# A change to a kernel

A Trainium2 kernel in raw Bass. Each change is traced through the code before it is run; then its result is given, and at the end why.

## The inputs

From the reference program:

~~~python
D_MODEL = 1024
BATCH = 1
SEQ = 1024
DEPTH = 2
CTX_LEN = 256
GRID_W = 64
N_MIXERS = 2
NA_HEADS = 16
NA_HEAD_DIM = D_MODEL // NA_HEADS
NA_WIN_ROWS = 8
NA_WIN_COLS = 16
DIFF_HEADS = 8
DIFF_HEAD_DIM = D_MODEL // (2 * DIFF_HEADS)
ROPE_THETA = 10000.0
Q_BLOCK = 128
N_EXPERTS = 16
N_GROUPS = 4
EXPERTS_PER_GROUP = N_EXPERTS // N_GROUPS
TOP_K = 2
D_EXPERT = 1024
N_MOD = 6
NORM_EPS = 1e-6
N_NA_LAYERS = (DEPTH + 1) // 2
N_DIFF_LAYERS = DEPTH // 2
kernel_name = "hybrid_natten_diffattn_grouped_moe_dit"
_drawn_inputs = setup_inputs
def setup_inputs(seed: int = 0) -> dict:
    key = jax.random.key(seed)
    ks = jax.random.split(key, 19)
    d = D_MODEL
    inv = d ** -0.5
    def normal(k, shape, std):
        return jax.random.normal(k, shape, jnp.float32) * std
    return {
        "x": normal(ks[0], (BATCH, SEQ, d), 1.0),
        "c": normal(ks[1], (BATCH, d), 1.0),
        "ctx": normal(ks[2], (BATCH, CTX_LEN, d), 1.0),
        "c_ctx": normal(ks[3], (d,), 1.0),
        "mod_w": normal(ks[4], (DEPTH, d, N_MOD * d), 0.5 * inv),
        "mod_b": normal(ks[5], (DEPTH, N_MOD * d), 0.02),
        "norm_mix": 1.0 + normal(ks[6], (DEPTH, d), 0.02),
        "norm_ffn": 1.0 + normal(ks[7], (DEPTH, d), 0.02),
        "w_qkv": normal(ks[8], (DEPTH, d, 3 * d), inv),
        "w_o": normal(ks[9], (DEPTH, d, d), inv),
        "na_rpb": normal(ks[10], (N_NA_LAYERS, NA_HEADS, 2 * NA_WIN_ROWS - 1, 2 * NA_WIN_COLS - 1), 0.1),
        "diff_lambda": normal(ks[11], (N_DIFF_LAYERS, 4, DIFF_HEAD_DIM), 0.1),
        "diff_subln": 1.0 + normal(ks[12], (N_DIFF_LAYERS, 2 * DIFF_HEAD_DIM), 0.02),
        "router_w": normal(ks[13], (d, N_EXPERTS), inv),
        "router_b": normal(ks[14], (N_EXPERTS,), 0.01),
        "expert_w_gate": normal(ks[15], (DEPTH, N_EXPERTS, d, D_EXPERT), inv),
        "expert_w_up": normal(ks[16], (DEPTH, N_EXPERTS, d, D_EXPERT), inv),
        "expert_w_down": normal(ks[17], (DEPTH, N_EXPERTS, D_EXPERT, d), D_EXPERT ** -0.5),
        "final_norm": 1.0 + normal(ks[18], (d,), 0.02),
    }
def setup_inputs(seed=0):
    import zlib
    import numpy as np
    out = dict(_drawn_inputs(seed))
    spreads = {}
    factors = {'norm_mix': 3.398, 'na_rpb': 4.908, 'diff_subln': 8.0, 'final_norm': 2.908}
    for name, (base, spread) in spreads.items():
        noise = np.random.default_rng([zlib.crc32(name.encode()), seed]).standard_normal(out[name].shape)
        drawn = base * np.exp(spread * noise) if base else spread * noise
        out[name] = jnp.asarray(drawn.astype(out[name].dtype))
    for name, factor in factors.items():
        out[name] = (out[name] * factor).astype(out[name].dtype)
    return out
~~~

## The kernel

This version passes the check below. Parts that the changes do not touch are left out, as marked.

~~~python
import math
from contextlib import ExitStack
from dataclasses import dataclass
import concourse.bass as bass
import numpy as np
from concourse import mybir
F32 = mybir.dt.float32
I32 = mybir.dt.int32
ACT = mybir.ActivationFunctionType
ALU = mybir.AluOpType
AX = mybir.AxisListType
P = 128
# ... lines 13 to 17 left out
NTOK = SEQ + CTX
GRID_W = 64
HALF = 512
NMOD = 6
NE, NG, EPG = 16, 4, 4
# ... lines 23 to 37 left out
FIXED = NE - 1
FIRST = (FIXED, 7)
REST = (P, NARROW)
RANKS = (tuple(range(FIXED)), (0, 12, 1, 13, 2, 14, 3, 4, 9, 5, 10, 6, 11, 7, 8))
BEHIND = FIXED - FIRST[1]
ITEMS = tuple(tuple(r[n] for n in o) for r, o in zip(ROOMS, RANKS))
# ... lines 44 to 107 left out
class Steps:
    def __init__(self, eng, sem, base=0):
        self.eng, self.sem, self.base, self.n = eng, sem, base, 0
    def then(self, ins):
        ins.then_inc(self.sem, 1)
        self.n += 1
        self.eng.wait_ge(self.sem, self.base + self.n)
# ... lines 115 to 122 left out
def build(nc, a):
# ... lines 124 to 145 left out
    with top:
# ... lines 147 to 152 left out
        table = sb(top, "table", [P, 64], I32)
# ... lines 154 to 163 left out
        UNIT = 4 * HALF
# ... lines 165 to 240 left out
        EARLY = (("q", 0, 512), ("k", 0, 512), ("q", 512, 512), ("k", 512, 512))
# ... lines 242 to 389 left out
        def ffn_norm(l, rw, oT, wo, wo_in, wq, s_st, ring, p_in):
# ... lines 391 to 394 left out
            with ExitStack() as c:
# ... lines 396 to 414 left out
                s_rows, s_y, s_g, s_x, s_ss, s_rstd, s_sc, s_h, s_tr, s_eva, s_evd, s_rt, s_lp, s_rw, s_ps = (sem(c, n) for n in (
# ... lines 416 to 431 left out
                def _(sp):
# ... lines 433 to 445 left out
                    for q in range(AHEAD):
                        sp.wait_ge(s_y, 7 * PAIRS - (1 if q < 2 else 0))
                        load_piece(sp, l, ring, p_in, 0, q)
                @block.tensor
                def _(pe):
                    def product(n, left, right):
                        for k in range(HK):
                            m = nc.tensor.matmul(bank(n % 3), left[:, k, :], right[:, k, :], start=k == 0, stop=k == HK - 1)
                        m.then_inc(s_y, 1)
# ... lines 455 to 546 left out
                def _(act):
# ... lines 548 to 562 left out
                    for p in range(PAIRS):
                        A, B = 2 * p - 2, 2 * p - 1
                        act.wait_ge(s_y, 7 * p + 1)
# ... lines 566 to 586 left out
                def _(dve):
                    v = nc.vector
                    def out_sum(p, n):
                        A, B = 2 * p, 2 * p + 1
                        if p:
                            dve.wait_ge(s_y, 7 * (p - 1) + (4, 3, 5, 6)[n])
# ... lines 593 to 606 left out
                    def summed(p, i, dst, src):
                        dve.wait_ge(s_y, 7 * p + i + 1)
# ... lines 609 to 739 left out
        def neighbourhood(hT, oT, wo_in, wq, w_in):
            with ExitStack() as c:
# ... lines 742 to 758 left out
                NPIECE, RING = 4 * len(UNITS), 3
                ring = oT[:, 2 * NTOK:2 * NTOK + RING * UNIT].rearrange("p (s n) -> p s n", s=RING)
# ... lines 761 to 782 left out
                order = (1, 2, 3, 4, 5, 6, 0, LT - 1, LT, LT + 1)
                NS = len(order)
                N_INT, N_LAT = 6, LT
                chunks = (("q", 0, 512), ("q", 512, 512), ("q", 1024, 256), ("k", 0, 512), ("k", 512, 512), ("k", 1024, 256),
# ... lines 787 to 792 left out
                def table(i):
# ... lines 794 to 814 left out
                def _(sp):
# ... lines 816 to 834 left out
                    def load_half(n):
# ... lines 836 to 839 left out
                        sp.dma_start(ring[:, n % RING, :], src[:, n % 8, u * UNIT:(u + 1) * UNIT]).then_inc(h_in[n % RING], 16)
# ... lines 841 to 891 left out
                def _(pool):
# ... lines 893 to 898 left out
                    def tables(g, first):
                        pool.wait_ge(s_raw, (g + 1) * 96)
                        if not first:
                            pool.wait_ge(s_pre, g * 2 * NS - 2 * (NS - N_INT))
                        back = lambda h: bass.AP(raw[:, h, :].tensor, h * NEAR + P - 1, [[2 * NEAR, P], [P, 3], [-1, P]])
                        v = lambda z: z.rearrange("p (j n) -> p j n", j=3)
                        for h in range(2):
                            nc.gpsimd.tensor_tensor(v(tb[:, h, T_INT:T_INT + NEAR]), back(h), v(con[:, C_INT:C_P4]), ALU.add).then_inc(s_tab, 1)
                        if not first:
                            pool.wait_ge(s_pre, g * 2 * NS - 2 * (NS - N_LAT))
                        for h in range(2):
                            nc.gpsimd.tensor_tensor(v(tb[:, h, T_EDGE:T_EDGE + NEAR]), back(h),
                                                    con[:, C_EDGE:C_INT].unsqueeze(1).to_broadcast([P, 3, P]), ALU.add).then_inc(s_tab, 1)
# ... lines 912 to 1122 left out
                def _(dve):
# ... lines 1124 to 1172 left out
                    def output(g, i):
                        dve.wait_ge(s_o, g * NS + i + 1)
                        nc.vector.tensor_copy(oT[:, g * NTOK + order[i] * P:g * NTOK + (order[i] + 1) * P], O).then_inc(s_oT, 1)
# ... lines 1176 to 1274 left out
        def differential(hT, oT, wo_in, wq, w_in):
            with ExitStack() as c:
# ... lines 1277 to 1314 left out
                chunks = [*EARLY, ("k", 1024, 256), ("v", 1, 3), ("v", 4, 3), ("v", 7, 3)]
# ... lines 1316 to 1614 left out
                def _(dve):
# ... lines 1616 to 1644 left out
                    def rotate(g, par, r):
                        kind, c0, w = chunks[r]
# ... lines 1647 to 1731 left out
        def load_piece(sp, l, ring, p_in, e, q):
            part = lambda n: a[n].rearrange("l e d f -> (l e d) f")[bass.ds((e + l * NE) * D, D), :].rearrange("(k p) f -> p k f", p=P)
            if q < 4:
                sp.dma_start(ring[q][:, :, 0:256], part("expert_w_gate")[:, :, q * 256:(q + 1) * 256]).then_inc(p_in[q], 16)
                sp.dma_start(ring[q][:, :, 256:512], part("expert_w_up")[:, :, q * 256:(q + 1) * 256]).then_inc(p_in[q], 16)
            else:
                sp.dma_start(ring[q][:, :, :], part("expert_w_down")[:, :, (q - 4) * HALF:(q - 3) * HALF]).then_inc(p_in[q], 16)
        def experts(l, ring, p_in, token, gate, xg, s_xg, h_in, wq, w_in, done_with):
            FB = D // P
            CM = ROOM_MAX
            F = FIRST[l]
            LASTB = BLOCKS0[l][FIXED - 1]
            NB = -(-CM // P)
            def fixed(j):
                if isinstance(j, Behind):
                    return F + j.k
                return j if isinstance(j, int) and j < F else None
            room = lambda j: REST[l] if fixed(j) is None else ITEMS[l][fixed(j)]
            slot = lambda j: j * P + (SLOT0[l][FIXED] - F * P) if fixed(j) is None else SLOT0[l][fixed(j)]
            narrow = lambda j: room(j) == NARROW
            middle = lambda j: room(j) == MIDDLE
# ... lines 1753 to 1755 left out
            first_block = lambda j: j + (BLOCKS0[l][FIXED] - F) if fixed(j) is None else BLOCKS0[l][fixed(j)]
            rows_of = lambda m: [(n * P, min(m, (n + 1) * P)) for n in range(-(-m // P))]
            blocks = lambda j: rows_of(room(j))
            rounds = lambda m: KD // 2 if m <= 256 else KD
            per_round = lambda j: KD // rounds(room(j))
            by_rows = lambda j: room(j) <= P
            def before(amounts, rest):
                total = [sum(amounts[:n]) for n in range(FIXED + 1)]
                def at(j):
                    if isinstance(j, Behind):
                        return j.n * rest + (total[F + j.k] - F * rest)
                    return total[j] if isinstance(j, int) and j <= F else j * rest + (total[F] - F * rest)
                return at
            ahead = lambda amounts, rest: [rest if n == F else m for n, m in enumerate(amounts)]
# ... lines 1770 to 1773 left out
            OLD = F if REST[l] == NARROW else 0
# ... lines 1775 to 1780 left out
            with ExitStack() as c:
# ... lines 1782 to 1788 left out
                s_ix, s_own, s_part, s_xt, s_xT, s_gu, s_sg, s_a, s_y, s_yT, s_yt, s_yr, s_st, s_go = (sem(c, n) for n in (
# ... lines 1790 to 1801 left out
                if l == 1:
                    at_z = rows[:, 2, HALF:HALF + 4]
                    at_zi = slots[:, LT:NT, :].rearrange("p t i -> p (t i)")
                    flat = lambda q, r: ring[q].rearrange("p k f -> p (k f)")[:, r * D:(r + 1) * D]
# ... lines 1806 to 1821 left out
                NB_ALL = NBLOCKS[l]
                B0, C0 = len(blocks(0)), room(0)
                yr_flat = yr[:, :, :].rearrange("p b d -> p (b d)")
# ... lines 1825 to 1832 stand in the diff
                row_marks = r("at_row", 2 * T * P)
                wide = r("wide", 9 * W)
                sc, sel, msel, oh1, oh2, ohs, cum, pos, t16 = (wide[:, n * W:(n + 1) * W] for n in range(9))
                cmpt = wide[:, W:W + 64 * NE]
                hi, lo, g4a, g4b, gw = (r(n, T * NG * 2) for n in ("hi", "lo", "g4a", "g4b", "gw"))
                t1, gt = r("t1", T), r("gt", T * 2)
                PAD = 8
                earlier = r("first_earlier", 3 * (PAD + T)).rearrange("p (n t) -> p n t", n=3)
# ... lines 1841 to 1857 stand in the diff
                s_md, s_pos0, s_row0, s_rowc = (sem(c, n) for n in ("mod_rows_in", "rt_first_ranked", "rt_first_along", "rt_first_copied"))
                TWICE, FOURFOLD = bank(7, 0, NB_ALL), bank(7, NB_ALL, 2 * NB_ALL)
# ... lines 1860 to 1866 stand in the diff
                xtb = lambda r, head=False: bank(r % 4 if head else (0, 1, 6, 7)[r % 4])
                rowb = (6, 7, 3)
                count = lambda eng: eng.value_load(nitem[0:1, 0:1], min_val=F + 1, max_val=F + RESTS[l])
                @block.vector
                def _(dve):
                    if OLD:
                        dve.sem_inc(s_hid, 2 * OLD)
                    ch = Steps(dve, s_ch)
# ... lines 1875 to 1894 left out
                    TIN, GIN = cend[:, 0:T].unsqueeze(2), cbuf[:, 0:T].unsqueeze(2)
# ... lines 1896 to 1898 left out
                    CH_CHOSEN[0] = ch.n
# ... lines 1900 to 1902 left out
                    CH_EARLIER[0] = ch.n
# ... lines 1904 to 1935 left out
                    ch.then(v.tensor_tensor(tot[:, :], cum[:, (T - 1) * NE:], ohs[:, (T - 1) * NE:], ALU.add))
# ... lines 1937 to 1944 left out
                    def first_product(b):
                        dve.wait_ge(s_sg, b + 1)
                        v.tensor_tensor(aT[:, b, 0:C0], sg[:, b % 2, 0:C0], gub(0, b, 1), ALU.mult).then_inc(s_a, 1)
                    dve.wait_ge(s_cnt, 1)
                    total = bank(7, 256, 256 + NE)
# ... lines 1950 to 1952 left out
                    ch.then(v.scalar_tensor_tensor(out=key[:, :], in0=total, scalar=16.0, in1=con[:, C_KEY:C_ROOM], op0=ALU.mult, op1=ALU.add))
                    ch.then(v.tensor_tensor(c3, inner(key[:, :]), outer(key[:, :]), ALU.is_gt))
                    ch.then(v.tensor_reduce(rank[:, :], c3, AX.X, ALU.add))
                    iota = con[:, C_IOTA:C_IOTA + NE]
# ... lines 1957 to 1963 stand in the diff
                        ch.then(v.tensor_reduce(dst[:, :], c3, AX.X, ALU.add))
                    ch.then(v.tensor_tensor(tot[:, :], total, room_of[:, :], ALU.subtract))
                    ch.then(v.tensor_scalar(tot[:, :], tot[:, :], 1.0 / REST[l], 1.0, ALU.mult, ALU.add))
                    ch.then(v.tensor_tensor(c3, outer(tot[:, :]), inner(con[:, C_THR:C_IOTA]), ALU.is_gt))
                    ch.then(v.tensor_reduce(nch[:, :], c3, AX.X, ALU.add))
                    ch.then(v.scalar_tensor_tensor(out=nch[:, :], in0=rank[:, :], scalar=float(FIXED), in1=nch[:, :], op0=ALU.is_equal, op1=ALU.max))
                    ch.then(v.tensor_copy(cend[:, :], nch[:, :]))
                    src, dst = cend, cbuf
                    for k in (1, 2, 4, 8):
# ... lines 1973 to 1979 stand in the diff
                    ch.then(v.tensor_tensor(jump[:, :], base[:, :], slot0[:, :], ALU.subtract))
                    dve.wait_ge(s_pos, 1)
                    place = bank(6, 0, W).rearrange("p (t e) -> p t e", e=NE)
                    each = lambda z: bc(z[:, :].unsqueeze(1), [P, T, NE])
                    ch.then(v.tensor_tensor(TE(t16), place, each(room_of), ALU.is_ge))
                    ch.then(v.tensor_tensor(TE(t16), TE(t16), each(jump), ALU.mult))
                    ch.then(v.tensor_tensor(TE(pos), place, each(slot0), ALU.add))
# ... lines 1987 to 1990 left out
                    if REST[l] < P:
                        ch.then(v.tensor_scalar(past[:, :], slotf[:, :], -float(SLOT0[l][FIXED]), 0.0, ALU.add, ALU.max))
                        ch.then(v.tensor_scalar(past[:, :], past[:, :], 6, None, ALU.logical_shift_right))
                        ch.then(v.tensor_copy(pastf[:, :], past[:, :]))
                        ch.then(v.scalar_tensor_tensor(out=slotf[:, :], in0=pastf[:, :], scalar=float(P - NARROW), in1=slotf[:, :], op0=ALU.mult, op1=ALU.add))
                    for i in range(2):
                        ch.then(v.tensor_copy(slots[:, 0:T, i], slotf[:, i * T:(i + 1) * T]))
                    both = lambda z: z[:, 0:2 * T].rearrange("p (i t) -> p i t", i=2)
# ... lines 1999 to 2004 stand in the diff
                        ch.then(v.tensor_tensor(at_row[:, i * T:(i + 1) * T, :], bc(n2(row[:, i:i + 1, :]), [P, T, P]),
                                                bc(tok[:, NT:NT + P].unsqueeze(1), [P, T, P]), ALU.is_equal))
                        n = slice(i * T, (i + 1) * T)
# ... lines 2008 to 2011 left out
                        CH_BLK[i] = ch.n
                    def item_tables():
                        ch.then(v.tensor_scalar(nitem[:, :], src[:, NE - 1:NE], float(F), None, ALU.add))
# ... lines 2015 to 2021 stand in the diff
                            ch.then(v.tensor_copy(table[:, 64 - BEHIND:64], order[:, F:FIXED]))
                        CH_TABLE[0] = ch.n
                    def tables():
                        dve.wait_ge(s_inv, 1)
                        dve.wait_ge(s_xg, 16 * B0)
# ... lines 2027 to 2032 stand in the diff
                            dve.wait_ge(s_twice, 1)
                            ch.then(v.tensor_copy(gate[:, 1, :], TWICE))
                            ch.then(v.tensor_copy(gate[:, 2, :], FOURFOLD))
                        CH_END[0] = ch.n
                    def take_x(j):
                        m = per_round(j)
                        for r in range(KD // m):
                            dve.wait_ge(s_xt, turned(j) + r + 5)
                            nc.vector.tensor_copy(xT[:, r * m:(r + 1) * m, 0:room(j)],
                                                  xtb(r)[:, 0:m * 256 if m > 1 else room(j)].rearrange("p (k c) -> p k c", k=m)[:, :, 0:room(j)]).then_inc(s_xT, 1)
# ... lines 2043 to 2063 left out
                    def narrow_item(j):
# ... lines 2065 to 2078 left out
                        if not isinstance(j, int):
                            dve.wait_ge(s_own, j - (F - 1))
                        dve.wait_ge(s_st, OLD_ST + stored(j))
                        dve.wait_ge(s_y, j * 8 + 16)
# ... lines 2083 to 2100 left out
                    def middle_item(j):
# ... lines 2102 to 2121 left out
                        dve.wait_ge(s_y, j * 8 + 16)
# ... lines 2123 to 2130 left out
                    def behind_columns():
                        for r in range(4):
                            dve.wait_ge(s_bx, r + 1)
                            nc.vector.tensor_copy(xT[:, 2 * r:2 * r + 2, NARROW:NARROW + ITEMS[l][F]],
                                                  xtb(r)[:, 0:512].rearrange("p (k c) -> p k c", k=2)[:, :, 0:ITEMS[l][F]]).then_inc(s_bxT, 1)
# ... lines 2136 to 2138 left out
                    def last_item(z):
# ... lines 2140 to 2154 left out
                        def gated_rows(h):
                            dve.wait_ge(s_st, OLD_ST + stored(z))
                            dve.wait_ge(s_y, z * 8 + 4 * h + 12)
# ... lines 2158 to 2193 left out
                    def item(j):
# ... lines 2195 to 2198 left out
                        C = room(j)
                        if fixed(j) is None:
                            dve.wait_ge(s_yr, j * 2)
                            nc.vector.tensor_copy(own[:, 0:2 - l, :], gate[:, 0:2 - l, bass.ds(first_block(j), 1)]).then_inc(s_own, 1)
                        for b in range(FB):
# ... lines 2204 to 2217 stand in the diff
                        if l == 1 and isinstance(j, int) and j == F - 1:
                            behind_columns()
                        if final(j):
# ... lines 2221 to 2223 left out
                        if fixed(j) is None:
                            dve.wait_ge(s_own, j - (F - 1))
# ... lines 2226 to 2231 left out
                        for h in range(2):
                            if by_rows(j):
                                dve.wait_ge(s_y, j * 8 + 4 * h + 12)
# ... lines 2235 to 2241 left out
                    for j in range(F):
                        item(j)
                    n = count(dve)
                    with dve.Fori(F, n) as j:
# ... lines 2246 to 2253 left out
                def _(sp):
                    sp.wait_ge(s_xg, 16 * B0)
                    for v in range(2 - l):
# ... lines 2257 to 2273 stand in the diff
                                sp.wait_ge(s_gu, i * 8 + 2 * q + 2)
                            else:
                                sp.wait_ge(s_y, i * 8 + 4 * (q - 4) + 4)
                            load_piece(sp, l, ring, p_in, e, q)
# ... lines 2278 to 2281 left out
                    if l == 1:
                        for k in range(BEHIND):
                            i = Behind(n, k)
                            e = sp.value_load(table[0:1, 64 - BEHIND + k:65 - BEHIND + k], min_val=0, max_val=NE - 1)
                            for q in range(6):
                                if q < 4:
                                    sp.wait_ge(s_gu, i * 8 + 2 * q + 2)
                                else:
                                    sp.wait_ge(s_y, i * 8 + 4 * (q - 4) + 4)
                                load_piece(sp, l, ring, p_in, e, q)
# ... lines 2292 to 2295 left out
                def gather(pool, j):
# ... lines 2297 to 2299 left out
                    else:
                        nc.gpsimd.tensor_copy(idx[:, :], token[:, bass.ds(first_block(j), 1)]).then_inc(s_ix, 1)
                        pool.wait_ge(s_ix, j - F)
# ... lines 2303 to 2309 left out
                def _(pool):
# ... lines 2311 to 2320 left out
                    for j in range(1, F + 1):
# ... lines 2322 to 2330 left out
                    if l == 1:
                        for b, (r0, r1) in enumerate(rows_of(ITEMS[l][F])):
                            at = BLOCKS0[l][F] + b
                            nc.gpsimd.indirect_dma_start(out=xg[0:r1 - r0, 1 + b, :], out_offset=None, in_=h_dram,
                                                         in_offset=bass.IndirectOffsetOnAxis(token[0:r1 - r0, at:at + 1], 0)).then_inc(s_xb, 16)
                    pool.wait_ge(s_ch, CH_TABLE[0])
                    n = count(pool)
                    with pool.Fori(F, n) as j:
                        gather(pool, j + 1)
                    if l == 1:
# ... lines 2341 to 2349 left out
                        def pairs(t):
                            if freed[t]:
                                pool.wait_ge(s_gu, z * 8 + 8 + freed[t])
# ... lines 2353 to 2365 left out
                        for t in range(LT):
                            if t == 2:
                                pool.wait_ge(s_gu, z * 8 + 16)
# ... lines 2369 to 2384 left out
                def _(pe):
                    pe.wait_ge(s_ch, CH_CHOSEN[0])
# ... lines 2387 to 2389 left out
                    pe.wait_ge(s_ch, CH_EARLIER[0])
                    nc.tensor.matmul(bank(2, 0, T), con[:, C_ONE:C_ONE + P], earlier[:, 1, PAD - 1:PAD - 1 + T], start=False, stop=True).then_inc(s_pos0, 1)
                    for t in range(T):
                        if t in (0, T // 2):
                            pe.wait_ge(s_ch, CH_FIRST[t // (T // 2)])
# ... lines 2395 to 2400 left out
                    def ranked():
                        pe.wait_ge(s_ch, CH_OH[0])
                        nc.tensor.matmul(bank(6, 0, W), con[:, C_TRI:C_TRI + P], ohs[:, :], start=True, stop=False)
                        nc.tensor.matmul(bank(6, 0, W), con[:, C_ONE:C_ONE + P], cum[:, :], start=False, stop=True).then_inc(s_pos, 1)
                        nc.tensor.matmul(bank(7, 256, 256 + NE), con[:, C_ONE:C_ONE + P], tot[:, :], start=True, stop=True).then_inc(s_cnt, 1)
                    def inverted():
                        pe.wait_ge(s_idx0, B0)
                        for n in range(2 * T):
                            if n % T == 0:
                                pe.wait_ge(s_ch, CH_BLK[n // T])
# ... lines 2411 to 2419 left out
                    pe.sem_inc(s_gu, 8)
                    pe.sem_inc(s_y, 8)
# ... lines 2422 to 2447 left out
                    def narrow_item(j):
                        side = lambda h: slice(h * NARROW, (h + 1) * NARROW)
                        pe.wait_ge(s_xT, turned(j + 1))
                        for n in range(2):
                            for h in range(2):
                                pe.wait_ge(p_in[2 * n + h], j * 32 + 32)
                            for k in range(KD):
                                for h in range(2):
                                    m = nc.tensor.matmul(bank(2 * n)[side(h)], xT[:, k, 0:NARROW], ring[2 * n + h][:, k, :],
                                                         start=k == 0, stop=k == KD - 1)
                                    if k == KD - 1:
                                        m.then_inc(s_gu, 2)
# ... lines 2460 to 2463 left out
                        for h in range(2):
                            pe.wait_ge(p_in[4 + h], j * 16 + 16)
                        for f in range(FB):
                            if f in (0, 4):
                                pe.wait_ge(s_a, j * 8 + f + 4)
                            for h in range(2):
                                m = nc.tensor.matmul(bank(4)[side(h)], aT[:, f, 0:NARROW], ring[4 + h][:, f, :],
                                                     start=f == 0, stop=f == FB - 1)
                                if f == FB - 1:
                                    m.then_inc(s_y, 4)
                    def middle_item(j):
                        m = 2 * middles(j)
                        side = lambda h: slice(h * NARROW, (h + 1) * NARROW)
                        def halves_of(n):
                            for k in range(KD):
                                for h in range(2):
                                    i = nc.tensor.matmul(bank(2 * n)[side(h)], xT[:, k, 0:NARROW], ring[2 * n + h][:, k, :],
                                                         start=k == 0, stop=k == KD - 1)
                            return i
                        def quarters_of(n):
                            for k in range(KD):
                                for q in range(4):
                                    w = ring[2 * n + q // 2][:, k, :].rearrange("p (w f) -> p w f", w=2)[:, :, (q % 2) * P:(q % 2 + 1) * P]
# ... lines 2487 to 2496 left out
                        for n in range(2):
                            for h in range(2):
                                pe.wait_ge(p_in[2 * n + h], j * 32 + 32)
                            if n == 0:
                                halves_of(0).then_inc(s_gq, 1)
                                quarters_of(0).then_inc(s_gu, 4)
                            else:
                                quarters_of(1).then_inc(s_gq, 1)
                                halves_of(1).then_inc(s_gu, 4)
# ... lines 2506 to 2509 left out
                        for h in range(2):
                            pe.wait_ge(p_in[4 + h], j * 16 + 16)
                        for f in range(FB):
                            if f in (0, 4):
                                pe.wait_ge(s_a, j * 8 + f + 4)
                            for h in range(2):
                                nc.tensor.matmul(bank(4)[side(h)], aT[:, f, 0:NARROW], ring[4 + h][:, f, :], start=f == 0, stop=f == FB - 1)
                        for f in range(FB):
                            for q in range(4):
                                i = nc.tensor.matmul(bank(5, 0, 2 * P)[quarter(q)], aT[:, f, NARROW:MIDDLE],
                                                     ring[4 + q // 2][:, f, (q % 2) * 2 * P:(q % 2 + 1) * 2 * P], start=f == 0, stop=f == FB - 1)
                        i.then_inc(s_y, 8)
                    def behind_transposes():
                        pe.wait_ge(s_xb, 16 * len(rows_of(ITEMS[l][F])))
                        for r in range(4):
                            pe.wait_ge(s_xT, turned(F) + r + 1)
                            for b, (r0, r1) in enumerate(rows_of(ITEMS[l][F])):
# ... lines 2527 to 2534 left out
                    def last_item(z):
                        pe.wait_ge(s_xT, turned(z + 1))
                        for b in range(FB):
                            if b % 2 == 0:
                                pe.wait_ge(p_in[b // 2], z * 32 + 32)
                            if b >= 2:
                                pe.wait_ge(s_a, z * 8 + b - 1)
                            for w in range(2):
                                for k in range(KD):
                                    m = nc.tensor.matmul(bank((b % 2) * 2 + w, 0, P), ring[b // 2][:, k, w * 256 + (b % 2) * P:w * 256 + (b % 2 + 1) * P],
                                                         xT[:, k, 0:P], start=k == 0, stop=k == KD - 1)
                            m.then_inc(s_gu, 1)
                        pe.wait_ge(s_yr, z * 2)
                        for h in range(2):
                            pe.wait_ge(p_in[4 + h], z * 16 + 16)
                            for f in range(FB):
                                if h == 0:
                                    pe.wait_ge(s_a, z * 8 + f + 1)
                                m = nc.tensor.matmul(bank(4 + h), aT[:, f, 0:P], ring[4 + h][:, f, :], start=f == 0, stop=f == FB - 1)
                            m.then_inc(s_y, 4)
# ... lines 2555 to 2558 left out
                    def item(j):
# ... lines 2560 to 2563 left out
                        C = room(j)
                        pe.wait_ge(s_xT, turned(j + 1))
                        for b in range(FB):
                            if b % 2 == 0:
                                pe.wait_ge(p_in[b // 2], j * 32 + 32)
                            if b >= 2:
                                pe.wait_ge(s_a, j * 8 + b - 1)
                            if b == 1 and fixed(j) and fixed(j) != F and len(rows_of(ITEMS[l][fixed(j) - 1])) > 2:
                                pe.wait_ge(s_yr, j * 2)
                            for w in range(2):
                                for k in range(KD):
                                    m = nc.tensor.matmul(gub(j, b, w), ring[b // 2][:, k, w * 256 + (b % 2) * P:w * 256 + (b % 2 + 1) * P],
# ... lines 2576 to 2584 stand in the diff
                                    for q in range(4):
                                        m = nc.tensor.matmul(FOURFOLD[quarter(q), :], ident[:, NARROW:MIDDLE], gate[:, 0, :], start=True, stop=True)
                                    m.then_inc(s_twice, 1)
                        if isinstance(j, int) and j == 0:
                            pe.wait_ge(s_ch, CH_END[0])
                        transposes(j + 1)
                        if l == 1 and isinstance(j, int) and j == F - 1:
                            behind_transposes()
                        def back(d):
                            pe.wait_ge(s_yT, turned_back(j) + d + 1)
                            if d == 0:
                                pe.wait_ge(s_xT, turned(j + 2))
                                if l == 1 and isinstance(j, int) and j == F - 1:
# ... lines 2598 to 2610 left out
                        if by_rows(j):
                            for h in range(2):
                                pe.wait_ge(p_in[4 + h], j * 16 + 16)
                                for f in range(FB):
                                    m = nc.tensor.matmul(bank(4 + h)[0:C], aT[:, f, 0:C], ring[4 + h][:, f, :],
                                                         start=f == 0, stop=f == FB - 1)
                                m.then_inc(s_y, 4)
# ... lines 2618 to 2620 left out
                        for d in range(KD):
                            if d % 4 == 0:
                                pe.wait_ge(p_in[4 + d // 4], j * 16 + 16)
                            for f in range(FB):
                                m = nc.tensor.matmul(yb(j, d), ring[4 + d // 4][:, f, (d % 4) * P:(d % 4 + 1) * P], aT[:, f, 0:C],
                                                     start=f == 0, stop=f == FB - 1)
                            m.then_inc(s_y, 1)
# ... lines 2628 to 2632 left out
                    for j in range(F):
                        item(j)
                    n = count(pe)
                    with pe.Fori(F, n) as j:
# ... lines 2637 to 2642 left out
                def _(act):
# ... lines 2644 to 2649 left out
                    def narrow_item(j):
                        for n in range(2):
                            act.wait_ge(s_gu, j * 8 + 4 * n + 12)
# ... lines 2653 to 2657 left out
                    def middle_item(j):
# ... lines 2659 to 2665 left out
                        act.wait_ge(s_gu, j * 8 + 12)
# ... lines 2667 to 2669 left out
                        act.wait_ge(s_gu, j * 8 + 16)
# ... lines 2671 to 2678 left out
                    def item(j):
# ... lines 2680 to 2683 left out
                        C = room(j)
                        for b in range(FB):
                            act.wait_ge(s_gu, j * 8 + b + 9)
                            nc.scalar.activation(sg[:, b % 2, 0:C], gub(j, b, 0), ACT.Silu).then_inc(s_sg, 1)
                        for d in range(0 if by_rows(j) else KD):
                            act.wait_ge(s_y, j * 8 + d + 9)
# ... lines 2690 to 2694 left out
                    for q in range(KD // m):
                        act.wait_ge(s_xt, q + 5)
                        nc.scalar.activation(xT[:, q * m:(q + 1) * m, 0:room(0)],
                                             xtb(q, True)[:, 0:m * 256 if m > 1 else room(0)].rearrange("p (k c) -> p k c", k=m)[:, :, 0:room(0)], ACT.Copy).then_inc(s_xT, 1)
                    for j in range(F):
                        item(j)
                    act.wait_ge(s_ch, CH_TABLE[0])
                    n = count(act)
                    with act.Fori(F, n) as j:
                        item(j)
                    end = n
                    if l == 1:
                        end = Behind(n, BEHIND - 1)
                        for k in range(BEHIND - 1):
                            item(Behind(n, k))
                        def silu(b):
                            act.wait_ge(s_gu, end * 8 + b + 9)
# ... lines 2712 to 2723 left out
                    act.wait_ge(s_st, OLD_ST + stored(end))
# ... lines 2725 to 2735 left out
        arena = sb(top, "arena", [P, 2 * KD * NTOK + 3 * D])
# ... lines 2737 to 2743 left out
        for l in range(2):
            h_in = [sem(top, f"h_stored{l}{n}") for n in range(2)]
            p_in = [sem(top, f"piece_in{n}") for n in range(6)]
            with ExitStack() as c:
# ... lines 2748 to 2752 left out
                ffn_norm(l, rw, oT, hT, wo_in, wq, h_in, arena_pieces, p_in)
            done_with = [s for s in stage_sems if all(s is not kept for kept in (*h_in, *p_in))]
            stage_sems.clear()
            with ExitStack() as c:
                ring = [*arena_pieces, sb(c, "last_piece", [P, KD, HALF])[:, :, :]]
                token = sb(c, "slot_tokens", [P, NBLOCKS[l]], I32)
                gate = rows[:, 2, 0:(2 + l) * NBLOCKS[l]].rearrange("p (v n) -> p v n", v=2 + l)
                s_xg = sem(c, "x_gathered")
                experts(l, ring, p_in, token, gate, xg, s_xg, h_in, wq, w_group_in[1], done_with)
            done_with = [*h_in, *p_in, *stage_sems]
# ... lines 2763 to 2785 left out
~~~

## The check

Each version is built for the chip and then run in the instruction-level simulator with its race detector on. The run must end, and the outputs must be finite and agree with the reference within bounds. A version can fail by a data race, a semaphore race, a deadlock, NaN or inf, wrong values, a read of memory that it has not written, or a refusal by the build. The simulator fills memory that was never written with NaN and refuses most reads of bytes that still belong to an earlier tile.

## Change 1, to the kernel above

~~~diff
--- before.py
+++ after.py
@@ -1825,8 +1825,8 @@
                 work = [ring[5].rearrange("p k f -> p (k f)"), xg[:, 2, :], yT[:, :, :].rearrange("p n c -> p (n c)"), yr_flat[:, 0:(3 - l) * D]]
                 sizes = [KD * HALF, D, 2 * CM, (3 - l) * D]
                 taken = [0] * len(work)
-                def r(name, n):
-                    i = min(i for i in range(len(work)) if taken[i] + n <= sizes[i])
+                def r(name, n, kept=False):
+                    i = min(i for i in range(len(work)) if taken[i] + n <= sizes[i] and not (kept and i == 1))
                     taken[i] += n
                     return work[i][:, taken[i] - n:taken[i]]
                 at_blk = [r("at_block", 2 * T * NB_ALL).rearrange("p (n w b) -> p n w b", w=2, b=NB_ALL) for _ in range(2)]
@@ -1841,17 +1841,18 @@
                 chosen0 = earlier[:, 0, PAD:]
                 first_tokens = r("first_tokens", C0)[0:1, :]
                 rb = router_bias
-                tot, nch, cend, cbuf, base = (r(n, NE) for n in ("total", "chunks", "end", "endb", "base"))
+                tot, nch, base = (r(n, NE) for n in ("total", "chunks", "base"))
+                cend, cbuf = (r(n, NE, kept=True) for n in ("end", "endb"))
                 cmpb = r("compare", NE * 16)
-                key, rank, room_of, slot0, jump, order = (r(n, NE) for n in ("key", "rank", "room", "slot0", "jump", "order"))
-                tab = r("table", 64)
+                key, rank, room_of, slot0, jump = (r(n, NE) for n in ("key", "rank", "room", "slot0", "jump"))
+                order, tab = r("order", NE, kept=True), r("table", 64, kept=True)
                 slotf, pastf, first = r("slotf", T * 2), r("pastf", T * 2), r("first_place", T)
                 tok = r("tok", NT + P + ROOM0)
                 blkf, row = (r(n, 2 * T).rearrange("p (i t) -> p i t", i=2) for n in ("blockf", "row"))
                 at_row = row_marks.rearrange("p (n c) -> p n c", c=P)
                 at_first = row_marks[:, 0:T * C0].rearrange("p (t c) -> p t c", c=C0)
-                blk = table[:, 0:2 * T].rearrange("p (i t) -> p i t", i=2)
-                past = table[:, 2 * T:4 * T]
+                blk = table[:, NE:NE + 2 * T].rearrange("p (i t) -> p i t", i=2)
+                past = table[:, NE + 2 * T:NE + 4 * T]
                 s_sig, s_ch, s_cnt, s_pos, s_tok, s_inv, s_idx, s_inv0, s_idx0, s_twice = (sem(c, n) for n in (
                     "rt_sigmoid", "rt_chain", "rt_counted", "rt_ranked", "rt_tok_in", "rt_slots_inverted", "rt_tokens_taken",
                     "rt_first_inverted", "rt_first_taken", "rt_gates_twice"))
@@ -1860,7 +1861,7 @@
                 GX, TOK, GC = bank(5, 0, NB_ALL), bank(5, NB_ALL, 2 * NB_ALL), bank(4, 0, NB_ALL)
                 bc = lambda ap, shape: ap.to_broadcast(shape)
                 CH_OH, CH_BLK, CH_GATE, CH_FIRST, CH_END, CH_TABLE = [0], [0, 0], [0], [0, 0], [0], [0]
-                CH_CHOSEN, CH_EARLIER = [0], [0]
+                CH_CHOSEN, CH_EARLIER, CH_ORDER = [0], [0], [0]
                 block = c.enter_context(nc.Block())
                 gub = lambda j, b, w: bank((b % 2) * 2 + w, 0, room(j))
                 yb = lambda j, d: bank(4 + d % 2, 0, room(j))
@@ -1957,7 +1958,8 @@
                     ch.then(v.tensor_tensor(c3, inner(rank[:, :]), outer(con[:, C_RANK + l * NE:C_RANK + (l + 1) * NE]), ALU.is_equal))
                     ch.then(v.tensor_tensor(c3, c3, inner(iota), ALU.mult))
                     ch.then(v.tensor_reduce(order[:, :], c3, AX.X, ALU.add))
-                    first_product(0)
+                    ch.then(v.tensor_copy(table[:, 0:F], order[:, 0:F]))
+                    CH_ORDER[0] = ch.n
                     for dst, c0 in ((room_of, C_ROOM), (slot0, C_SLOT0)):
                         ch.then(v.tensor_tensor(c3, outer(rank[:, :]), inner(iota), ALU.is_equal))
                         ch.then(v.tensor_tensor(c3, c3, inner(con[:, c0 + l * NE:c0 + (l + 1) * NE]), ALU.mult))
@@ -1973,7 +1975,7 @@
                         ch.then(v.tensor_copy(dst[:, 0:k], src[:, 0:k]))
                         ch.then(v.tensor_tensor(dst[:, k:], src[:, k:], src[:, 0:NE - k], ALU.add))
                         src, dst = dst, src
-                    first_product(1)
+                    first_product(0)
                     ch.then(v.tensor_tensor(base[:, :], src[:, :], nch[:, :], ALU.subtract))
                     ch.then(v.tensor_scalar(base[:, :], base[:, :], float(REST[l]), float(SLOT0[l][FIXED]), ALU.mult, ALU.add))
                     ch.then(v.tensor_tensor(base[:, :], base[:, :], room_of[:, :], ALU.subtract))
@@ -1999,6 +2001,7 @@
                     ch.then(v.tensor_scalar(blk[:, :, :], slots[:, 0:T, :].rearrange("p t i -> p i t"), 7, None, ALU.logical_shift_right))
                     ch.then(v.tensor_copy(blkf[:, :, :], blk[:, :, :]))
                     ch.then(v.scalar_tensor_tensor(out=row[:, :, :], in0=blkf[:, :, :], scalar=-128.0, in1=both(slotf), op0=ALU.mult, op1=ALU.add))
+                    first_product(1)
                     n2 = lambda z: z.rearrange("p i t -> p (i t)").unsqueeze(2)
                     blks = con[:, C_IOTA:C_IOTA + NB_ALL] if NB_ALL <= 64 else tok[:, NT:NT + NB_ALL]
                     def marked(i):
@@ -2015,7 +2018,6 @@
                         i3 = cmpt[:, :].rearrange("p (i e) -> p i e", e=NE)
                         ch.then(v.tensor_tensor(i3, bc(con[:, C_IOTA:C_HALF].unsqueeze(2), [P, 64, NE]), bc(src[:, :].unsqueeze(1), [P, 64, NE]), ALU.is_ge))
                         ch.then(v.tensor_reduce(tab[:, :], i3, AX.X, ALU.add))
-                        ch.then(v.tensor_copy(table[:, 0:F], order[:, 0:F]))
                         END = F + RESTS[l] + 1
                         ch.then(v.tensor_scalar(table[:, F:END], tab[:, 0:END - F], float(NE - 1), None, ALU.min))
                         if F < FIXED:
@@ -2027,6 +2029,7 @@
                         v.tensor_copy(token[:, B0:], TOK[:, B0:]).then_inc(s_idx, 1)
                         ch.then(v.tensor_copy(gate[:, 0, :], GX))
                         CH_GATE[0] = ch.n
+                    def other_gates():
                         if l == 0:
                             ch.then(v.tensor_copy(gate[:, 1, :], GC))
                         else:
@@ -2204,14 +2207,15 @@
                             if isinstance(j, int) and j == 0:
                                 if b < 2:
                                     continue
-                                if b == 3:
+                                if b == 2:
                                     marked(0)
-                                elif b == 4:
+                                elif b == 3:
                                     marked(1)
                                 elif b == 5:
+                                    tables()
                                     item_tables()
                                 elif b == 6:
-                                    tables()
+                                    other_gates()
                             dve.wait_ge(s_sg, j * 8 + b + 1)
                             nc.vector.tensor_tensor(aT[:, b, 0:C], sg[:, b % 2, 0:C], gub(j, b, 1), ALU.mult).then_inc(s_a, 1)
                         take_x(j + 1)
@@ -2257,17 +2261,28 @@
                         sp.dma_start(rows[:, v, :], mods[l, v, 5 * D:6 * D].partition_broadcast(P)).then_inc(s_md, 16)
                     for q in range(AHEAD, 5):
                         load_piece(sp, l, ring, p_in, 0, q)
+                    sp.wait_ge(s_ch, CH_ORDER[0])
+                    e = sp.value_load(table[0:1, 1:2], min_val=0, max_val=NE - 1)
+                    for q in range(2):
+                        sp.wait_ge(s_gu, 8 + 2 * q + 2)
+                        load_piece(sp, l, ring, p_in, e, q)
                     sp.wait_ge(s_ch, CH_TABLE[0])
                     sp.wait_ge(s_inv, 1)
                     load_piece(sp, l, ring, p_in, 0, 5)
                     sp.wait_ge(s_xg, moved(2))
+                    for q in range(2, 6):
+                        if q < 4:
+                            sp.wait_ge(s_gu, 8 + 2 * q + 2)
+                        else:
+                            sp.wait_ge(s_y, 8 + 4 * (q - 4) + 4)
+                        load_piece(sp, l, ring, p_in, e, q)
                     if l == 0:
                         for n, r in enumerate((1, 0)):
                             for v in range(2):
                                 dst = norm_columns.rearrange("p (n k v) -> p n k v", n=2, v=2)[:, n, :, v]
                                 sp.dma_start(dst, mods[1, v, r * D:(r + 1) * D].rearrange("(k p) -> p k", p=P), allow_slow_non_contiguous=True).then_inc(s_cols, 16)
                     n = count(sp)
-                    with sp.Fori(1, n) as i:
+                    with sp.Fori(2, n) as i:
                         e = sp.value_load(table[0:1, bass.ds(i, 1)], min_val=0, max_val=NE - 1)
                         for q in range(6):
                             if q < 4:
@@ -2576,9 +2591,9 @@
                                                          xT[:, k, x0(j):x0(j) + C], start=k == 0, stop=k == KD - 1)
                             m.then_inc(s_gu, 1)
                             if isinstance(j, int) and j == 0:
-                                if b == 5:
+                                if b == 4:
                                     inverted()
-                                elif b == 6 and l == 1:
+                                elif b == 5 and l == 1:
                                     pe.wait_ge(s_ch, CH_GATE[0])
                                     for h in range(2):
                                         nc.tensor.matmul(TWICE[h * NARROW:(h + 1) * NARROW, :], ident[:, 0:NARROW], gate[:, 0, :], start=True, stop=True)
~~~

### Trace

1. The hunks, in order.
 - `r` gains `kept`, which bars work area 1 (`xg[:, 2, :]`).
 - `cend`, `cbuf`, `order` and `tab` are allocated with `kept=True`. `blk` moves to `table[:, 16:16+2T]` and `past` to `table[:, 16+2T:16+4T]`.
 - `CH_ORDER` is new.
 - `table[:, 0:F]` is written right after `order`; `first_product(0)` leaves that place.
 - `first_product(0)` replaces `first_product(1)` after the prefix sum.
 - `first_product(1)` now follows `row`.
 - The late copy into `table[:, 0:F]` goes.
 - `tables` is split: `other_gates` writes the later gate versions and `CH_END`.
 - DVE, item 0: `marked(0)` at b=2, `marked(1)` at b=3, `tables` then `item_tables` at b=5, `other_gates` at b=6.
 - SP: item 1's pieces 0 and 1 load early and 2 to 5 after `moved(2)`; the loop starts at 2.
 - PE: `inverted` at b=4, the TWICE/FOURFOLD products at b=5.

2. Allocation. Does `kept` leave any request without room? It bars 16+16+16+64 = 112 words per partition from area 1. The others are ring[5] with 8*512 = 4096 words, yT with 2*CM, and yr with 3072 or 2048. `NBLOCKS` and `ROOM_MAX` are in omitted lines, so the total cannot be formed. The shift is small and every `r` call after it may still use area 1.

3. `table` columns. F is 15 for l=0 and 7 for l=1, from `FIRST = (FIXED, 7)`. The new copy writes columns 0..14 or 0..6. `blk` covers 16..35 at T=10, or 16..31 at T=8; `past` ends at 56 or 48, inside 64. SP's `value_load(table[0:1, 1:2])` reads column 1 while DVE may write `blk`: disjoint. `item_tables` writes `table[:, F:END]` and, for l=1, the last BEHIND = 8 columns; the last readers of `blk` and `past` are earlier DVE steps, each closed by `ch.then`. Column 1 is not rewritten, because the late copy is removed.

4. Is `order` final when copied? `ch.then(v.tensor_reduce(order[:, :], c3, AX.X, ALU.add))` is its writer, and the step's own wait precedes the copy. `CH_ORDER[0] = ch.n` then includes the copy. SP's body is traced after DVE's, as with `CH_TABLE`, so it reads the filled value. The int32 copy has the operands of the old one.

5. SP's early loads. For q=0, `sp.wait_ge(s_gu, 8 + 2 * q + 2)` is 10. PE starts `s_gu` with `sem_inc(s_gu, 8)`, so 10 means blocks 0 and 1 of item 0 are complete, and these are the only readers of ring[0] (`ring[b // 2]`). For q=1 the value 12 means b=2 and b=3, the readers of ring[1]. Could the new increments meet item 0's wait `p_in[b // 2] >= 32`? No: PE passed that wait before the block whose completion SP awaits. Item 1 then brings the count to 64, which is `j * 32 + 32` at j=1.

6. Remaining pieces. q=2 and q=3 wait for 14 and 16. q=4 and q=5 wait for `s_y` 12 and 16, matching `i * 8 + 4 * (q - 4) + 4` at i=1. Item 0's piece 5 is still issued before item 1's piece 5. `sp.Fori(2, n)` skips exactly the item done by hand, and `count` gives n at least F+1, so the range is sound.

7. Does SP now block something it must feed? Before its new waits it has issued pieces up to 4, `range(AHEAD, 5)`. To reach `s_gu` 12, PE needs p_in[0], p_in[1], and `s_a` 2 for b=3. `s_a` 1 and 2 come from `first_product(0)` and `first_product(1)`, which wait `s_sg` 1 and 2, hence only PE blocks 0 and 1. Those need no `s_a`. Piece 5 is needed only in the down product. No cycle.

8. DVE and PE hand in hand. `first_product(0)` comes before `dve.wait_ge(s_pos, 1)`; `s_pos` is incremented ahead of `s_cnt` in `ranked`, and DVE has already passed `s_cnt`. PE b=2 needs `s_a` 1, b=3 needs 2, b=4 needs 3. DVE does `marked(0)`, aT 2, `marked(1)`, aT 3. PE after b=4 runs `inverted`, which waits `CH_BLK[0]` and `CH_BLK[1]`; both are set without waiting for b=4 or later. DVE aT 4 needs `s_sg` 5, from PE b=4. At b=5 DVE waits `s_inv`, given by `inverted` right after b=4. PE b=5 needs `s_a` 4, done. For l=1 PE then waits `CH_GATE`, reached inside `tables` before `item_tables`. DVE's `s_twice` wait is at b=6, after PE's b=5 work; aT 5 between them needs `s_sg` 6, from PE b=5, whose increment precedes the gate products. PE b=6 needs `s_a` 5. All close.

9. `marked(0)` is earlier and writes `row_marks`, which `at_first` shares. Can PE still be reading `at_first`? DVE has waited `s_sg` 2, so PE block 1 of item 0 is complete. The first inversion stands ahead of item 0 on PE: the gathered tokens feed `transposes` and xT. The Trainium skill (TensorE) states that MATMULs start and complete in program order. Its exact lines are partly omitted, but this dependence needs them first.

10. `item_tables` now follows `s_idx`, which can release Pool's gather for item 1 into xg. Which operands still matter? It reads `src`, `tab`, `order`, `con` and `cmpt`. After k = 1, 2, 4, 8 the swap leaves `src` as `cend`; both it and `cbuf` are kept out of area 1, as are `tab` and `order`. `cmpt` lies in `wide`, of 9*160 = 1440 or 9*128 = 1152 words; neither fits in area 1's 1024, so `min` cannot choose it. `nitem` and `table` are separate. The gather cannot reach these.

11. The other areas. ring[5] is filled only after `CH_TABLE` and `s_inv`, and `CH_TABLE` now follows both `tables` and `item_tables`; `other_gates` reads only PSUM and writes only gate. yT and yr receive item 0's down results, which need aT 7 on DVE, after `item_tables`. Neither is overtaken.

12. Consumers of the counters. `CH_END` is still above `CH_TABLE`, and PE waits on it before `transposes(1)`, thus before `count(pe)`. Pool, ACT and SP wait `CH_TABLE` before `count`. PE's gate reads wait `CH_GATE`.

13. PSUM. `inverted` writes banks 4 and 5 at b=4; item 0's gate/up uses banks 0 to 3. DVE reads bank 5 after `s_inv`. TWICE and FOURFOLD go to bank 7, whose `total` was last read before `marked`; PE is released by `CH_GATE`. DVE reads them after `s_twice`, and `transposes(1)`, which may write banks 6 and 7, waits `CH_END`. For l=0, GC in bank 4 is read in `other_gates`, and the down product needs `s_a` 8 behind it. No pair is unordered, so the skill's PSUM collision by bank and quadrant does not arise.

14. ACT's `sg[:, b % 2]` is overwritten for b only after `s_gu` b+9, hence after PE passed `s_a >= b - 1`, which is the read of b-2. Delaying the first products keeps this.

15. Weighing. No printed line yields a fault. The riskiest new access is `item_tables` reading scratch after the token release; it closes with `kept=True` on its small operands and with the size of `wide`. Next is SP's early reload of ring[0], closed by `s_gu` 10. What remains is the unseen scratch total and omitted lines. The forecast is that the version passes.

Verdict before the run: it passes the check (chance of passing: 87 in 100).

### Result

The version passed the check. It also gave the right result on a Trainium2 chip.

## Why change 1 passed

A near version failed with a data race:

~~~text
RaceCondition: Single-core race (core 0)
WRITE(arena) without proper synchronization with prior op READ(arena) which is DVE instruction #1095, but this WRITE is only synchronized with DVE instructions through #1093. The current op is SDMA packets on SWDGE queue 0 (qPoolDynamic) engines 0,1,2,3,4,5,6,7,8,9,10,11,12,13,14,15 (#4 on engine 0).
[cut]
~~~

From that version to this one:

~~~diff
--- before.py
+++ after.py
@@ -1826,6 +1826,6 @@
                 sizes = [KD * HALF, D, 2 * CM, (3 - l) * D]
                 taken = [0] * len(work)
-                def r(name, n):
-                    i = min(i for i in range(len(work)) if taken[i] + n <= sizes[i])
+                def r(name, n, kept=False):
+                    i = min(i for i in range(len(work)) if taken[i] + n <= sizes[i] and not (kept and i == 1))
                     taken[i] += n
                     return work[i][:, taken[i] - n:taken[i]]
@@ -1842,8 +1842,9 @@
                 first_tokens = r("first_tokens", C0)[0:1, :]
                 rb = router_bias
-                tot, nch, cend, cbuf, base = (r(n, NE) for n in ("total", "chunks", "end", "endb", "base"))
+                tot, nch, base = (r(n, NE) for n in ("total", "chunks", "base"))
+                cend, cbuf = (r(n, NE, kept=True) for n in ("end", "endb"))
                 cmpb = r("compare", NE * 16)
-                key, rank, room_of, slot0, jump, order = (r(n, NE) for n in ("key", "rank", "room", "slot0", "jump", "order"))
-                tab = r("table", 64)
+                key, rank, room_of, slot0, jump = (r(n, NE) for n in ("key", "rank", "room", "slot0", "jump"))
+                order, tab = r("order", NE, kept=True), r("table", 64, kept=True)
                 slotf, pastf, first = r("slotf", T * 2), r("pastf", T * 2), r("first_place", T)
                 tok = r("tok", NT + P + ROOM0)
~~~

The weakest point is `item_tables()`, which now runs after `tables()`. `tables()` copies the token numbers and raises `s_idx`, and it does so before `item_tables` has read its scratch. Pool's gathers write `xg`, and area 1 of the scratch is `xg[:, 2, :]`. Before the change, `item_tables` stood ahead of that signal.

Here `cend`, `cbuf`, `order` and `tab` are taken with `kept=True`, and `not (kept and i == 1)` bars area 1. `cmpt` lies in `wide`, which has 1440 or 1152 words and cannot fit the 1024 words of area 1.

The near version lacks exactly those lines. The message reports a `WRITE(arena)` by SDMA packets on `qPoolDynamic`, ordered with DVE only through #1093, against a read by DVE #1095. That fits a gather released by `s_idx` landing on scratch that `item_tables` still reads. The operand is likely one of the prefix-sum buffers or `tab`, since the message names only `arena`. Which gather it is also stays likely, because Pool's wait stands in omitted lines.

The deciding rule comes from the code and the message: scratch may share bytes with the destination of a later DMA only if its last use by a compute engine is complete before that DMA is released.

The trace in hindsight. The forecast was right. Step 10 decided it: it asked what `item_tables` reads after the token release and closed each operand, with 9*160 = 1440 and 9*128 = 1152 against 1024. The recount agrees for 112 words barred by `kept`, `blk` and `past` ending at 56 or 48, `s_gu` 10 to 16 and `s_y` 12 and 16. Steps 2, 9 and 13 rested partly on left-out lines: the room sizes, the first inversion, and the waits before the down product. The result settles the open scratch total, because the kernel built. The simulator run and the chip run both support the orders that steps 9 and 13 inferred for this input.

To carry over. When work is moved behind a signal that releases a DMA, list every scratch operand it reads or writes and check that none shares bytes with that DMA's destination.
